# A change to a kernel

A Trainium2 kernel in Tile. Each change is traced through the code before it is run; then its result is given, and at the end why.

## The inputs

From the reference program:

~~~python
D_MODEL = 1024
BATCH = 1
SEQ = 1024
DEPTH = 2
CHUNK = 64
Q_BLOCK = 128
HEAD_DIM = 64
NEG_INF = -1e30
LN_EPS = 1e-5
RMS_EPS = 1e-6
MLA_HEADS = 8
MLA_Q_RANK = 384
MLA_KV_RANK = 256
MLA_NOPE = 64
MLA_ROPE = 32
MLA_V = 64
ROPE_THETA = 10000.0
SWA_HEADS = 8
SWA_KV_HEADS = 2
SWA_WINDOW = 128
SWA_LEFT_CHUNKS = SWA_WINDOW // CHUNK
FOX_HEADS = 8
CK_HEADS = 8
CK_LEFT_CHUNKS = 8
REL_MAX = 256
REL_TABLE = REL_MAX + CHUNK
D_FF = -(-8 * D_MODEL // (3 * 256)) * 256
DEEPNORM_ALPHA = (2 * DEPTH) ** 0.25
DEEPNORM_BETA = (8 * DEPTH) ** -0.25
AB_SPLITS = (MLA_Q_RANK, MLA_KV_RANK, MLA_ROPE, SWA_HEADS * HEAD_DIM, SWA_KV_HEADS * HEAD_DIM, SWA_KV_HEADS * HEAD_DIM)
CD_SPLITS = (FOX_HEADS * HEAD_DIM,) * 3 + (FOX_HEADS,) + (CK_HEADS * HEAD_DIM,) * 3
AB_MIX = MLA_HEADS * MLA_V + SWA_HEADS * HEAD_DIM
CD_MIX = (FOX_HEADS + CK_HEADS) * HEAD_DIM
kernel_name = 'hybrid_chunk_causal_mla_swa_fox_relpos_deepnorm'
_drawn_inputs = setup_inputs
def setup_inputs(seed: int = 0) -> dict:
    key = jax.random.key(seed)
    ks = jax.random.split(key, 20)
    ne, no = (DEPTH + 1) // 2, DEPTH // 2
    f32 = jnp.float32
    def normal(k, shape, scale):
        return jax.random.normal(k, shape, f32) * scale
    def gain(k, shape):
        return 1.0 + normal(k, shape, 0.02)
    return {
        'x': normal(ks[0], (BATCH, SEQ, D_MODEL), 1.0),
        'ab_w_in': normal(ks[1], (ne, D_MODEL, sum(AB_SPLITS)), D_MODEL ** -0.5),
        'ab_q_norm': gain(ks[2], (ne, MLA_Q_RANK)),
        'ab_w_uq': normal(ks[3], (ne, MLA_Q_RANK, MLA_HEADS * (MLA_NOPE + MLA_ROPE)), MLA_Q_RANK ** -0.5),
        'ab_kv_norm': gain(ks[4], (ne, MLA_KV_RANK)),
        'ab_w_ukv': normal(ks[5], (ne, MLA_KV_RANK, MLA_HEADS * (MLA_NOPE + MLA_V)), MLA_KV_RANK ** -0.5),
        'ab_sinks': normal(ks[6], (ne, SWA_HEADS), 0.5),
        'ab_w_out': normal(ks[7], (ne, AB_MIX, D_MODEL), DEEPNORM_BETA * AB_MIX ** -0.5),
        'cd_w_in': normal(ks[8], (no, D_MODEL, sum(CD_SPLITS)), D_MODEL ** -0.5),
        'cd_b_forget': jax.random.uniform(ks[9], (no, FOX_HEADS), dtype=f32, minval=1.0, maxval=5.0),
        'cd_rel_bias': normal(ks[10], (no, REL_TABLE, CK_HEADS), 0.2),
        'cd_w_out': normal(ks[11], (no, CD_MIX, D_MODEL), DEEPNORM_BETA * CD_MIX ** -0.5),
        'ln1_g': gain(ks[12], (DEPTH, D_MODEL)),
        'ln1_b': normal(ks[13], (DEPTH, D_MODEL), 0.02),
        'ffn_w_gate': normal(ks[14], (DEPTH, D_MODEL, D_FF), D_MODEL ** -0.5),
        'ffn_w_up': normal(ks[15], (DEPTH, D_MODEL, D_FF), D_MODEL ** -0.5),
        'ffn_w_down': normal(ks[16], (DEPTH, D_FF, D_MODEL), DEEPNORM_BETA * D_FF ** -0.5),
        'ln2_g': gain(ks[17], (DEPTH, D_MODEL)),
        'ln2_b': normal(ks[18], (DEPTH, D_MODEL), 0.02),
    }
def setup_inputs(seed=0):
    import zlib
    import numpy as np
    out = dict(_drawn_inputs(seed))
    spreads = {}
    factors = {'ab_q_norm': 8.0, 'ab_kv_norm': 8.0, 'ab_sinks': 74.785, 'cd_rel_bias': 8.0}
    for name, (base, spread) in spreads.items():
        noise = np.random.default_rng([zlib.crc32(name.encode()), seed]).standard_normal(out[name].shape)
        drawn = base * np.exp(spread * noise) if base else spread * noise
        out[name] = jnp.asarray(drawn.astype(out[name].dtype))
    for name, factor in factors.items():
        out[name] = (out[name] * factor).astype(out[name].dtype)
    return out
~~~

## The kernel

This version passes the check below. Parts that the changes do not touch are left out, as marked.

~~~python
import math
from contextlib import ExitStack
import numpy as np
import concourse.bass as bass
import concourse.tile as tile
from concourse import mybir
from concourse.masks import make_identity
from concourse._compat import with_exitstack
F32 = mybir.dt.float32
F32R = mybir.dt.float32r
AF = mybir.ActivationFunctionType
ALU = mybir.AluOpType
PSUM = bass.MemoryType.PSUM
DRAM = bass.MemoryType.DRAM
S = 1024
D = 1024
P = 128
KT = D // P
TT = S // P
HD = 64
FF = 2816
NF = FF // P
ALPHA = 4.0 ** 0.25
LN_EPS = 1e-5
RMS_EPS = 1e-6
NEG = -1e30
WC = 512
CFG = dict(gp=29, wrp=3, whp=5, sp=3, hp=3, bp=2, tp=2, pd=3, ps=2, pt=2, pv=1)
def fv(ap):
    return ap.bitcast(F32)
class Core:
    def __init__(self, ctx, tc):
        self.nc = nc = tc.nc
        self.tc = tc
        pool = lambda name, bufs, **kw: ctx.enter_context(tc.tile_pool(name=name, bufs=bufs, **kw))
        self.cp = pool("cp", 1)
        self.gp = pool("gp", CFG["gp"])
        self.wrp = pool("wrp", CFG["wrp"])
        self.whp = pool("whp", CFG["whp"])
        self.sp = pool("sp", CFG["sp"])
        self.hp = pool("hp", CFG["hp"])
        self.bp = pool("bp", CFG["bp"])
# ... lines 43 to 46 left out
        self.pd = pool("pd", CFG["pd"], space=PSUM)
        self.ps = pool("ps", CFG["ps"], space=PSUM)
        self.pt = pool("pt", CFG["pt"], space=PSUM)
# ... lines 50 to 52 left out
        self.ident = self.cp.tile([P, P], F32, name="ident")
        make_identity(nc, self.ident)
        self.mhalf = self.cp.tile([P, 1], F32, name="mhalf")
        nc.gpsimd.memset(self.mhalf, -0.5)
    def nm(self, s):
        self.n += 1
        return f"{s}_{self.n}"
    def g(self, dt=F32R):
        return self.gp.tile([P, 1024], dt, tag="g", name=self.nm("g"))
    def h(self):
        return self.hp.tile([P, 2, 1024], F32R, tag="h", name=self.nm("h"))
    def halves(self):
        h = self.h()
        return h[:, 0, :], h[:, 1, :]
    def s(self):
        return self.sp.tile([P, 1024], F32, tag="s", name=self.nm("s"))
    def t(self, tag="t"):
        return self.tp.tile([P, 512], F32, tag=tag, bufs=3 if tag == "dt" else 2, name=self.nm("t"))
    def b(self):
        return self.bp.tile([P, 1024], F32, tag="b", name=self.nm("b"))
    def m(self, w=1, tag="m"):
        return self.mp.tile([P, 8], F32, tag=tag, name=self.nm("m"))[:, 0:w]
    def psd(self):
        return self.pd.tile([P, 512], F32, tag="d", name=self.nm("pd"))
    def pss(self):
        return self.ps.tile([P, 512], F32, tag="s", name=self.nm("ps"))
    def pst(self):
        return self.pt.tile([P, 512], F32, tag="t", name=self.nm("pt"))
    def psv(self):
        return self.pv.tile([P, 512], F32, tag="v", name=self.nm("pv"))
    def split(self, hi, lo, src):
        self.nc.scalar.copy(hi, src)
        self.nc.vector.tensor_tensor(lo, src, fv(hi), op=ALU.subtract)
    def weight(self, src, cols, hl=None):
        raw = self.wrp.tile([P, WC], F32, tag="wr", name=self.nm("wr"))[:, 0:cols]
        if hl is None:
            hl = self.whp.tile([P, 2, WC], F32R, tag="wh", name=self.nm("wh"))
        hl = hl[:, :, 0:cols]
        self.nc.sync.dma_start(raw, src)
        if self.wpool:
            self.nc.scalar.copy(hl[:, 0, :], raw)
            self.nc.gpsimd.tensor_tensor(hl[:, 1, :], raw, fv(hl[:, 0, :]), op=ALU.subtract)
        else:
            self.split(hl[:, 0, :], hl[:, 1, :], raw)
        return hl
    def ftile(self, src, tile=lambda: None):
        return [self.weight(src[i], 512, tile()) for i in range(2)]
    def mm3(self, out, stat, mov, first, last):
        for i, (a, c) in enumerate(((0, 0), (0, 1), (1, 0))):
            self.nc.tensor.matmul(out, stat[a], mov[c], start=first and i == 0, stop=last and i == 2)
    def fproj(self, ws, xt, half):
        out = self.psd()
        for k in range(KT):
            hl = ws[k // 4]
            c = (k % 4) * P
            self.mm3(out, (hl[:, 0, c : c + P], hl[:, 1, c : c + P]), self.feat(xt, k, half), k == 0, k == KT - 1)
        return out
    def load_row_bcast(self, ap):
        t = self.b()
        self.nc.sync.dma_start(t, ap.partition_broadcast(P))
        return t
    def rstd(self, var, eps):
        r = self.m()
        self.nc.gpsimd.tensor_scalar(r, var, 1.0, eps, op0=ALU.mult, op1=ALU.add)
        r2 = self.m(1, "r2")
        self.nc.gpsimd.tensor_tensor(r2, r, self.mhalf, op=ALU.pow)
        return r2
    def ln_stats(self, y):
        nc = self.nc
        st = self.stp.tile([P, 2, 6], F32, tag="st", name=self.nm("st"))
        for i in range(2):
            nc.vector.bn_stats(st[:, i, :], y[:, i * 512 : i * 512 + 512])
        mv = self.m(2, "mv")
        nc.vector.bn_aggr(mv, st)
        return mv, self.rstd(mv[:, 1:2], LN_EPS)
    def ln_scale(self, y, stats, g):
        nc = self.nc
        mv, r = stats
        nm = self.m(1, "nm")
        nc.vector.scalar_tensor_tensor(nm, mv[:, 0:1], -1.0, r, op0=ALU.mult, op1=ALU.mult)
        nc.scalar.activation(y, y, AF.Identity, bias=nm, scale=r)
        nc.gpsimd.tensor_tensor(y, y, g, op=ALU.mult)
    def ln_turn(self, y, xt, tt):
        nc = self.nc
        for q in range(2):
            p = self.pst()
            for k in range(4):
                c = (q * 4 + k) * P
                nc.tensor.transpose(p[:, k * P : k * P + P], y[:, c : c + P], self.ident)
            o = slice(tt % 4 * P, tt % 4 * P + P)
            for k in range(2):
                hi, lo = (x[q * 2 + k][tt // 4][:, :, o] for x in xt)
                self.split(hi, lo, p[:, k * 256 : k * 256 + 256].rearrange("p (k c) -> p k c", k=2))
    def ln_pipe(self, y, g, b, xt, done):
        st = {}
        nc = self.nc
        n = TT if xt is not None else TT - 2
        def push(tt):
            if 0 <= tt - 1 < n:
                self.ln_scale(y[tt - 1], st[tt - 1], g)
            if tt < TT:
                st[tt] = self.ln_stats(y[tt])
            z = tt - 2
            if 0 <= z < TT:
                if z < n:
                    nc.vector.tensor_tensor(y[z], y[z], b, op=ALU.add)
                    done(z, y[z])
                if xt is not None:
                    self.ln_turn(y[z], xt, z)
            if n <= tt < TT:
                mv, r = st[tt]
                for op, s, row in ((ALU.subtract, mv[:, 0:1], g), (ALU.mult, r, b)):
                    for o in (slice(0, 512), slice(512, D)):
                        nc.vector.scalar_tensor_tensor(y[tt][:, o], y[tt][:, o], s, row[:, o], op0=op,
                                                       op1=ALU.mult if row is g else ALU.add)
                        if row is b:
                            done(tt, y[tt][:, o], o)
        return push
    def new_xt(self):
        return [[[self.g().rearrange("p (k c) -> p k c", k=2) for _ in range(2)] for _ in range(KT // 2)] for _ in range(2)]
    @staticmethod
    def feat(xt, k, half):
        return tuple(x[k // 2][half][:, k % 2, :] for x in xt)
    @staticmethod
    def feat_tt(xt, k, tt):
        o = slice(tt % 4 * P, tt % 4 * P + P)
        return tuple(x[k // 2][tt // 4][:, k % 2, o] for x in xt)
    def sums_x(self, xt):
        nc = self.nc
        r = []
        for l in range(2):
            b = lambda k, half: fv(xt[l][k][half])
            t = [(self.g() if 4 * l + i < 5 else self.s().bitcast(F32R)).rearrange("p (k c) -> p k c", k=2) for i in range(4)]
            for i, (x, z) in enumerate(((b(0, 1), b(0, 0)), (b(1, 1), fv(t[0])), (b(1, 1), b(0, 1)), (b(1, 0), fv(t[1])))):
                nc.gpsimd.tensor_tensor(t[i], x, z, op=ALU.subtract)
            r.append(t)
        return [(r[0][i], r[1][i]) for i in range(4)]
    def sums_w(self, wg, wu):
        nc = self.nc
        s = [x for _ in range(2) for x in self.b().bitcast(F32R).rearrange("p (s l c) -> s p l c", s=2, l=2)]
        k = lambda w, i: fv(w[0][:, :, i * 256 : i * 256 + 256])
        for i, (x, z, op) in enumerate(((k(wu, 0), k(wu, 1), ALU.add), (fv(s[0]), k(wg, 0), ALU.subtract),
                                        (k(wg, 0), k(wu, 0), ALU.subtract), (k(wg, 1), fv(s[1]), ALU.subtract))):
            nc.gpsimd.tensor_tensor(s[i], x, z, op=op)
        return s
    def cross(self, out, w, x, first, last):
        for i, (k, a) in enumerate(((0, 0), (0, 1), (1, 0), (1, 1))):
            self.nc.tensor.matmul(out, w[:, a, k * P : k * P + P], x[1 - a][:, k, :], start=first and i == 0, stop=last and i == 3)
    def gate_up(self, wg, wu, xt, xs):
        nc = self.nc
        ss = self.sums_w(wg, wu)
        blk = lambda w, i: w[0][:, :, i * 256 : i * 256 + 256]
        orig = lambda k, half: (xt[0][k][half], xt[1][k][half])
        def part(w, half, extra):
            p = self.psd()
            for k in range(KT):
                hl = w[k // 4]
                c = slice((k % 4) * P, (k % 4) * P + P)
                hi, lo = self.feat(xt, k, half)
                prods = ((0, hi),) if k < 4 else ((0, hi), (0, lo), (1, hi))
                for i, (a, x) in enumerate(prods):
                    nc.tensor.matmul(p, hl[:, a, c], x, start=k + i == 0, stop=extra is None and k == KT - 1 and i == 2)
            if extra is not None:
                self.cross(p, *extra, False, True)
            return p
        def single(p, w, x):
            self.cross(p, w, x, True, True)
            return p
        def add(x, z, tag):
            o = self.t(tag)
            nc.vector.tensor_tensor(o, x, z, op=ALU.add)
            return o
        def gated(g, u):
            nc.scalar.activation(g, g, AF.Silu)
            nc.vector.tensor_tensor(u, u, g, op=ALU.mult)
            return u
        m1 = self.t("dt")
        nc.scalar.copy(m1, single(self.psv(), blk(wg, 0), orig(0, 0)))
        g0 = add(part(wg, 0, (blk(wg, 1), orig(1, 0))), m1, "t")
        c21 = part(wu, 0, (blk(wu, 1), xs[3]))
        u2 = add(single(self.pst(), ss[1], xs[1]), m1, "dt")
        u3 = add(single(self.pst(), ss[2], xs[2]), u2, "dt")
        yield gated(g0, add(c21, u3, "o"))
        m5 = single(self.pst(), ss[0], xs[0])
        nc.vector.tensor_tensor(u2, m5, u2, op=ALU.add)
        nc.vector.tensor_tensor(u3, m5, u3, op=ALU.add)
        g1 = add(part(wg, 1, (ss[3], orig(1, 1))), u2, "t")
        yield gated(g1, add(part(wu, 1, None), u3, "o"))
    def swiglu_ln(self, xt, y, wgu, wd, lng, lnb, xt_next, done, open_ln):
        nc = self.nc
        xs = None
        cuts = list(range(0, NF - 4, 2)) + [NF - 4, NF]
        for c0, c1 in zip(cuts[:-1], cuts[1:]):
            hs, ds = [], []
            last = c1 == NF
            ws = {}
            plain = lambda f: f < 2 or f == NF - 1
            for f, half in [(f, half) for half in range(2) for f in (0, 1)] if c0 == 0 else [(f, half) for f in range(c0, c1) for half in range(2)]:
                if half == 0:
                    tile = (lambda: self.g().rearrange("p (l c) -> p l c", l=2)) if f == 1 else lambda: None
                    ws[f] = [self.ftile(wgu[2 * f + i], tile) for i in range(2)]
                    hs.append((self.g(), self.g()) if f == NF - 1 else self.halves())
                    if not plain(f):
                        gu = self.gate_up(*ws[f], xt, xs)
                h = hs[f - c0]
                o = slice(half * 512, half * 512 + 512)
                if plain(f):
                    pg = self.fproj(ws[f][0], xt, half)
                    sil = self.t()
                    nc.scalar.activation(sil, pg, AF.Silu)
                    pu = self.fproj(ws[f][1], xt, half)
                    hf = self.t("o")
                    nc.vector.tensor_tensor(hf, pu, sil, op=ALU.mult)
                else:
                    hf = next(gu)
                self.split(h[0][:, o], h[1][:, o], hf)
                if f == 0 and half == 0:
                    open_ln(TT)
                    open_ln(TT + 1)
            if c0 == 0:
                xs = self.sums_x(xt)
            if last:
                push = self.ln_pipe(y, self.load_row_bcast(lng), self.load_row_bcast(lnb), xt_next, done)
            for n in range(2):
                ds.append([self.weight(wd[f * P : f * P + P, n * 512 : n * 512 + 512], 512,
                                       self.g().rearrange("p (l c) -> p l c", l=2) if last and n == 1 and f >= NF - 3 else None)
                           for f in range(c0, c1)])
            for n, tt in [(n, tt) for tt in range(TT) for n in range(2)] if last else [(n, tt) for n in range(2) for tt in range(TT)]:
                o = slice(n * 512, n * 512 + 512)
                p = self.pss()
                for i in range(c1 - c0):
                    self.mm3(p, (hs[i][0][:, tt * P : tt * P + P], hs[i][1][:, tt * P : tt * P + P]),
                             (ds[n][i][:, 0], ds[n][i][:, 1]), i == 0, i == c1 - c0 - 1)
                if c0 == 0:
                    nc.vector.scalar_tensor_tensor(y[tt][:, o], y[tt][:, o], ALPHA, p, op0=ALU.mult, op1=ALU.add)
                else:
                    nc.vector.tensor_tensor(y[tt][:, o], p, y[tt][:, o], op=ALU.add)
                if last and n == 1:
                    push(tt)
        return push
class Row:
    def __init__(self, weight, pre, a, n, t, v, m):
        self.weight, self.pre, self.stages = weight, pre, (a, n, t, v, m)
def nop():
    pass
def chain(jobs):
    ready = jobs[0][0]()
    for i, (_, body) in enumerate(jobs):
        now, ready = ready, jobs[i + 1][0]() if i + 1 < len(jobs) else None
        yield from body(now)
def drain(gen):
    for _ in gen:
        pass
class Mixers(Core):
    def stream(self, groups):
        live = []
        def step(new, pump):
            if new is not None:
                live.insert(0, [new, 0])
                new.stages[0]()
            for age in (1, 2, 3, 4):
                if age == 2:
                    pump(0.5)
                for r in live:
                    if r[1] == age:
                        r[0].stages[age]()
            pump(1.0)
            for r in live:
                r[1] += 1
            while live and live[-1][1] > 4:
                live.pop()
        for make, fill, cost in groups:
            rows = make()
            total = sum(r.weight for r in rows)
            spent, due = [0.0], [0.0]
            def pump_to(x):
                while spent[0] < x:
                    c = next(fill, None)
                    if c is None:
                        spent[0] = float("inf")
                    else:
                        spent[0] += c
            for i, r in enumerate(rows):
                if i == 0:
                    r.pre()
                if i + 2 < len(rows):
                    rows[i + 2].pre()
                base, part = due[0], cost * r.weight / total
                step(r, lambda f: pump_to(base + part * f))
                due[0] = base + part
            if make is not groups[-1][0]:
                drain(fill)
        for _ in range(5):
            step(None, lambda f: None)
        drain(fill)
    def fproj_steps(self, ws, xt, half, nk, evac):
        out = self.psd()
        o = slice(half * 512, half * 512 + 512)
        for k in range(nk):
            hl = ws[k // 4]
            c = (k % 4) * P
            self.mm3(out, (hl[:, 0, c : c + P], hl[:, 1, c : c + P]), self.feat(xt, k, half), k == 0, k == nk - 1)
            if k % 2 == 1:
                yield 1.3
        evac(out, o)
        yield 0.0
    def tok_steps(self, xt, tt, ws, n, evac):
        p = self.psd()[:, 0:n]
        nk = len(ws)
        for k in range(nk):
            self.mm3(p, self.feat_tt(xt, k, tt), ws[k], k == 0, k == nk - 1)
            if k % 2 == 1:
                yield 6 * n / 2400.0
        evac(p, tt)
        yield 0.0
    def out_weights(self, wo, kts, j0, j1, tile):
        ws = []
        for j in range(j0, j1):
            n, k = j // 4, kts[j % 4]
            ws.append(self.weight(wo[k * P : k * P + P, n * 512 : n * 512 + 512], 512, tile().rearrange("p (l c) -> p l c", l=2)))
        return ws
    def out_proj(self, o_scr, x_src, ws, kts, y, push=None, more=None):
        nc = self.nc
        load = lambda tt: self.weight(o_scr[tt, :, kts[0] : kts[-1] + 1, :].rearrange("p k c -> p (k c)"), 512)
        nxt = load(0)
        if more is not None:
            ws = ws + more()
        for tt in range(TT):
            oh, nxt = nxt, load(tt + 1) if tt + 1 < TT else None
            if x_src is not None:
                nc.sync.dma_start(y[tt], x_src[tt * P : tt * P + P, :])
            for n in range(2):
                o = slice(n * 512, n * 512 + 512)
                p = self.psd()
                for i in range(4):
# ... lines 388 to 390 left out
                    if i % 2 == 1:
                        yield 1.3
                if x_src is not None:
                    nc.vector.scalar_tensor_tensor(y[tt][:, o], y[tt][:, o], ALPHA, p, op0=ALU.mult, op1=ALU.add)
                else:
                    nc.vector.tensor_tensor(y[tt][:, o], y[tt][:, o], p, op=ALU.add)
            if push is not None:
                push(tt)
    def attention_rows(self, pre, qk, bias, vt, scale, lo_kb, store):
        nc = self.nc
        rows = []
        for j in range(TT // 2):
            pair = {}
            for qi in range(2):
                rows.append(self.attention_row(pre if j + qi == 0 else nop, qk, bias, vt, scale, lo_kb, store, j, qi, pair))
        return rows
    def attention_row(self, pre, qk, bias, vt, scale, lo_kb, store, j, qi, pair):
        nc = self.nc
        i = 2 * j + qi
        first, last = lo_kb(2 * j), 2 * j + 1
        k0 = lo_kb(i)
        nkb = i - k0 + 1
        w = nkb * P
        st = {}
        def a():
            sb = st["s"] = self.s()
            cuts = [0, w] if w <= 512 else [0, ((nkb + 1) // 2) * P, w]
            m = -3.0e38
            for x, y in zip(cuts[:-1], cuts[1:]):
                p = self.pss()[:, 0 : y - x]
                qk(p, i, k0 * P + x, y - x)
# ... lines 422 to 429 left out
        def n():
            sb, rc = st["s"], self.m(1, "rc")
            nc.vector.reciprocal(rc, st["sm"])
            nc.gpsimd.tensor_scalar(sb[:, 0:w], sb[:, 0:w], rc, 1.0, op0=ALU.mult, op1=ALU.mult)
        def t():
            sb = st["s"]
            for g in range(first // 4, last // 4 + 1):
                if g not in pair:
                    pair[g] = self.h().rearrange("p l (k q) -> p l k q", q=256)
                b0, b1 = max(4 * g, k0), min(4 * g + 4, i + 1)
                z0, z1 = max(4 * g, first), min(4 * g + 4, last + 1)
                q = slice(qi * P, qi * P + P)
                for zz in ((z0, min(b0, z1)), (max(b1, z0), z1)):
                    if zz[1] > zz[0]:
                        nc.gpsimd.memset(fv(pair[g][:, :, zz[0] - 4 * g : zz[1] - 4 * g, q]), 0.0)
                if b1 <= b0:
                    continue
                tp = self.pst()
                for kb in range(b0, b1):
                    nc.tensor.transpose(tp[:, (kb - b0) * P : (kb - b0) * P + P],
                                        sb[:, (kb - k0) * P : (kb - k0) * P + P], self.ident)
                src = tp[:, 0 : (b1 - b0) * P].rearrange("p (k q) -> p k q", q=P)
                dst = slice(b0 - 4 * g, b1 - 4 * g)
                self.split(pair[g][:, 0, dst, q], pair[g][:, 1, dst, q], src)
        def v():
            pv = st["pv"] = self.psv()[:, 0:256]
            c = 0
            for kb in range(first, last + 1):
                for l in range(2):
                    nc.tensor.matmul(pv, vt(kb), pair[kb // 4][:, l, kb % 4, :], start=c == 0,
                                     stop=c == 2 * (last + 1 - first) - 1)
                    c += 1
        def m():
            self.merge(st["pv"], 256, lambda o: store(j * 256, o), scale != 1.0)
        return Row(1.0 + nkb, pre, a, n, t, v if qi else nop, m if qi else nop)
    def merge(self, pv, w, store, spare=False):
        t = self.t("t")
        self.nc.scalar.copy(t[0:HD, 0:w], pv[HD:P])
        o = self.t("o")
        if spare:
            self.nc.scalar.copy(o[0:HD, 0:w], pv[0:HD])
            self.nc.gpsimd.tensor_tensor(o[0:HD, 0:w], o[0:HD, 0:w], t[0:HD, 0:w], op=ALU.add)
        else:
            self.nc.vector.tensor_tensor(o[0:HD, 0:w], pv[0:HD], t[0:HD, 0:w], op=ALU.add)
        store(o[0:HD, 0:w])
    def o_dst(self, o_scr, kt, row, q0, nq):
        a = o_scr[q0 // P : q0 // P + nq // P, row : row + HD, kt, :]
        return a.rearrange("t p c -> p t c")
    def qk64(self, qt, ql, kt, r):
        nc = self.nc
        def f(p, i, c, w):
            q = slice(i * P, i * P + P)
            nc.tensor.matmul(p, qt[:, q], kt[:, c : c + w], start=True, stop=False)
            nc.tensor.matmul(p, ql[r : r + HD, q], kt[r : r + HD, c : c + w], start=False, stop=True)
        return f
    def pair_jobs(self, xt, wqk, i0, out, open_ln=None):
        nc = self.nc
        tiles = {}
        def q_evac(p, o):
            if "q" not in tiles:
                tiles["q"] = out["q"] = [self.g() for _ in range(3)]
            qa, qb, ql = tiles["q"]
            for t, r in ((qa, 0), (qb, HD)):
                nc.scalar.mul(t[r : r + HD, o], p[r : r + HD], 0.125)
                nc.sync.dma_start(fv(t[HD - r : P - r, o]), fv(t[r : r + HD, o]))
                nc.vector.scalar_tensor_tensor(ql[r : r + HD, o], p[r : r + HD], 0.125, fv(t[r : r + HD, o]),
                                               op0=ALU.mult, op1=ALU.subtract)
        def k_evac(p, o):
            if "k" not in tiles:
                tiles["k"] = out["k"] = [self.g() for _ in range(2)]
            for t, r in zip(tiles["k"], (0, HD)):
                nc.scalar.copy(t[r : r + HD, o], p[r : r + HD])
                nc.vector.tensor_tensor(t[HD - r : P - r, o], p[r : r + HD], fv(t[r : r + HD, o]), op=ALU.subtract)
        def body(evac):
            def f(ws):
                for half in range(2):
                    yield from self.fproj_steps(ws, xt, half, KT, evac)
            return f
        if open_ln is not None:
            def both(ws):
                for half in range(2):
                    yield from self.fproj_steps(ws[0], xt, half, KT, q_evac)
                    yield from self.fproj_steps(ws[1], xt, half, KT, k_evac)
                    if half == 0:
                        open_ln(TT)
                        open_ln(TT + 1)
            return [(lambda: (self.ftile(wqk[i0]), self.ftile(wqk[i0 + 1])), both)]
        return [(lambda: self.ftile(wqk[i0]), body(q_evac)), (lambda: self.ftile(wqk[i0 + 1]), body(k_evac))]
    def v_jobs(self, xt, load, out):
        def evac(p, tt):
            if tt % 4 == 0:
                for q in range(2):
                    out.setdefault(q, []).append(self.g().rearrange("p (t h d) -> p t h d", t=4, h=2))
            for q in range(2):
                t = out[q][tt // 4][:, tt % 4]
                self.split(t[:, :, 0:HD], t[:, :, HD:P], p[:, q * P : q * P + P].rearrange("p (h d) -> p h d", d=HD))
        def body(ws):
            for tt in range(TT):
                yield from self.tok_steps(xt, tt, ws, 256, evac)
        return [(load, body)]
    def v_weights(self, src, nchunk):
        ws = [self.weight(src[i], 512) for i in range(nchunk)]
        return [(w[:, 0, c : c + 256], w[:, 1, c : c + 256]) for w in ws for c in (0, 256)]
    def mixer_cd(self, xt, wqk, wv, wf, bf, relb, o_scr, c_scr, out_early, open_ln):
# ... lines 534 to 536 left out
        def proj(n):
            jobs = []
            if n % 2 == 0:
                g = n // 2
                jobs += self.v_jobs(xt, lambda: self.v_weights(wv[g * 4 : g * 4 + 4], 4), vs[g])
            return self.pair_jobs(xt, wqk, 2 * n, qk[n], open_ln if n == 0 else None) + jobs
        def gate(w):
            st["cq"] = self.forget_gate(xt, w, bf, c_scr)
            yield 0.0
        first = proj(0)
        drain(chain(first[:1] + [(lambda: self.weight(wf, 64), gate)] + first[1:]))
        def make(n):
            def rows():
                typ, pair = n // 4, n % 4
                r = []
                for hh in range(2):
                    head = pair * 2 + hh
                    bt = {}
                    if typ == 0:
                        def pre(bt=bt, head=head):
                            bt[0] = self.b()
                            nc.sync.dma_start(bt[0], c_scr[head : head + 1, :].partition_broadcast(P))
                        bias = self.fox_bias(bt, st["cq"], head)
                        lo = lambda i: 0
                    else:
                        def pre(bt=bt, head=head):
                            bt[0] = self.b()
                            nc.sync.dma_start(bt[0][:, 0:640], relb[head])
                            nc.gpsimd.memset(bt[0][0:HD, 576:640], NEG)
                            nc.gpsimd.memset(bt[0][HD:P, 0:HD], NEG)
                        bias = lambda i, c, w, rest, bt=bt: bt[0][:, 640 - rest : 640 - rest + w]
                        lo = lambda i: max(0, i - 4)
                    vt = lambda kb, v=vs[n // 2][pair % 2], hh=hh: v[kb // 4][:, kb % 4, hh, :]
                    dst = lambda q0, o, kt=typ * 4 + pair, hh=hh: nc.sync.dma_start(
                        self.o_dst(o_scr, kt, hh * HD, q0, 256), o.rearrange("p (t c) -> p t c", c=P))
                    r += self.attention_rows(pre, self.qk64(qk[n]["q"][hh], qk[n]["q"][2], qk[n]["k"][hh], hh * HD),
                                             bias, vt, 1.0, lo, dst)
                return r
            return rows
        cost = lambda n: 34.0 if n == 7 else 20.8 + (20.8 if n % 2 == 1 else 0.0)
        self.stream([(make(n), chain(proj(n + 1)) if n < 7 else out_early(), cost(n)) for n in range(8)])
    def fox_bias(self, bt, cq, head):
        nc = self.nc
        def f(i, c, w, rest):
            t = self.t("dt")[:, 0:w]
            if c + w < (i + 1) * P:
                nc.scalar.activation(t, bt[0][:, c : c + w], AF.Identity, bias=cq[:, i, head : head + 1], scale=-1.0)
            else:
                nc.gpsimd.tensor_scalar(t, bt[0][:, c : c + w], -1.0, cq[:, i, head : head + 1], op0=ALU.mult, op1=ALU.add)
                nc.gpsimd.affine_select(out=t[:, w - P : w], in_=t[:, w - P : w], pattern=[[-1, P]],
                                        compare_op=ALU.is_ge, fill=NEG, base=0, channel_multiplier=1)
            return t
        return f
    def forget_gate(self, xt, w, bf, c_scr):
        nc = self.nc
        z = self.cp.tile([P, 8, 8], F32, name="fz")
        bfb = self.cp.tile([P, 8], F32, name="bfb")
        nc.sync.dma_start(bfb, bf.partition_broadcast(P))
        fT = self.s()
        for half in range(2):
# ... lines 597 to 601 left out
        for tt in range(TT):
            nc.tensor.transpose(t[:, tt * 8 : tt * 8 + 8], fT[0:8, tt * P : tt * P + P], self.ident[0:8, 0:8])
        nc.vector.tensor_tensor(z, t[:, 0:64].rearrange("p (t h) -> p t h", h=8),
                                bfb.unsqueeze(1).to_broadcast([P, 8, 8]), op=ALU.add)
        zf = z.rearrange("p t h -> p (t h)")
        mn, u, tq = (self.t(x)[:, 0:64] for x in ("t", "o", "dt"))
        nc.vector.tensor_scalar(mn, zf, 0.0, 1.0, op0=ALU.min, op1=ALU.mult)
        nc.vector.scalar_tensor_tensor(u, mn, 2.0, zf, op0=ALU.mult, op1=ALU.subtract)
        nc.scalar.activation(u, u, AF.Exp)
        nc.vector.tensor_scalar(tq, u, 1.0, 2.0, op0=ALU.mult, op1=ALU.add)
        r = self.cp.tile([P, 64], F32, name="fr")
# ... lines 613 to 615 left out
        acc = self.cp.tile([P, 64], F32, name="facc")
        nc.gpsimd.memset(acc, 1.0 / 19)
        for n in (17, 15, 13, 11, 9, 7, 5, 3, 1):
            nc.vector.tensor_tensor(acc, acc, tq, op=ALU.mult)
# ... lines 620 to 623 left out
        for half in range(2):
            p = self.pst()
            for i in range(4):
                nc.tensor.transpose(p[0:8, i * P : i * P + P], z[:, half * 4 + i, :], self.ident)
            nc.scalar.copy(lf[0:8, half * 512 : half * 512 + 512], p[0:8])
        ones = self.s()
        nc.gpsimd.memset(ones[0:8], 1.0)
        cT = self.s()
        nc.vector.tensor_tensor_scan(cT[0:8], ones[0:8], lf[0:8], 0.0, op0=ALU.mult, op1=ALU.add)
        nc.sync.dma_start(c_scr, cT[0:8])
        cq = self.cp.tile([P, 8, 8], F32, name="cq")
        t = self.pst()
        for tt in range(TT):
            nc.tensor.transpose(t[:, tt * 8 : tt * 8 + 8], cT[0:8, tt * P : tt * P + P], self.ident[0:8, 0:8])
        nc.vector.tensor_copy(cq, t[:, 0:64].rearrange("p (t h) -> p t h", h=8))
        return cq
    def swa_kv(self, xt, wqs, sinks, w):
        nc = self.nc
        sk = self.cp.tile([P, 8], F32, name="sk")
        nc.sync.dma_start(sk, sinks.partition_broadcast(P))
        nsk = self.cp.tile([P, 8], F32, name="nsk")
        nc.vector.tensor_scalar(nsk, sk, -1.0, 1.0, op0=ALU.mult, op1=ALU.mult)
        kk, kl = [self.g() for _ in range(2)], self.g()
        for half in range(2):
            o = slice(half * 512, half * 512 + 512)
            p = self.fproj(w, xt, half)
            for v in range(2):
                r = slice(v * HD, v * HD + HD)
                nc.scalar.copy(kk[v][r, o], p[r])
                nc.scalar.copy(kk[v][HD - v * HD : P - v * HD, o], p[r])
                nc.vector.tensor_tensor(kl[r, o], p[r], fv(kk[v][r, o]), op=ALU.subtract)
        w = self.ftile(wqs[1])
        vf = self.s()
        for half in range(2):
            nc.scalar.copy(vf[:, half * 512 : half * 512 + 512], self.fproj(w, xt, half))
        vs = [self.g().rearrange("p (t d) -> p t d", d=P) for _ in range(2)]
        for q in range(2):
            t = self.pst()
            for i in range(4):
                c = (q * 4 + i) * P
                nc.tensor.transpose(t[:, i * P : i * P + P], vf[:, c : c + P], self.ident)
            tv = t.rearrange("p (t d) -> p t d", d=P)
            for v in range(2):
# ... lines 667 to 669 left out
    def swa_q_jobs(self, g, xt, wqs, out):
        nc = self.nc
        hr, lr = slice(g * HD, g * HD + HD), slice(HD - g * HD, P - g * HD)
        def evac(pr):
            def f(p, o):
                if len(out) < 2 * pr + 2:
                    out.extend(self.g() for _ in range(2))
                for z in range(2):
                    t = out[pr * 2 + z]
                    pz = p[z * HD : z * HD + HD]
                    nc.scalar.mul(t[hr, o], pz, 0.125)
                    nc.vector.scalar_tensor_tensor(t[lr, o], pz, 0.125, fv(t[hr, o]), op0=ALU.mult, op1=ALU.subtract)
            return f
        def body(pr):
            def f(ws):
                for half in range(2):
                    yield from self.fproj_steps(ws, xt, half, KT, evac(pr))
            return f
        return [(lambda pr=pr: self.ftile(wqs[2 + g * 2 + pr]), body(pr)) for pr in range(2)]
    def swa_rows(self, g, qs, swab, o_scr):
        bt = {}
        def pre():
            bt[0] = self.b().rearrange("p (h k) -> p h k", k=256)
            self.nc.sync.dma_start(bt[0], swab[g])
        return [self.swa_row(g, i, qs, bt, pre if i == 0 else nop, o_scr) for i in range(TT)]
    def swa_row(self, g, i, qs, bt, pre, o_scr):
# ... lines 696 to 704 left out
        def a():
            sb = st["s"] = self.s().rearrange("p (h k) -> p h k", k=256)
            mx = self.m(4, "mx")
            for hp in range(2):
                p = self.pss().rearrange("p (h k) -> p h k", k=256)
                for z in range(2):
                    h = hp * 2 + z
                    nc.tensor.matmul(p[:, z, 0:kw], qs[h][:, q], kk[g][:, ks], start=True, stop=False)
                    nc.tensor.matmul(p[:, z, 0:kw], qs[h][zr, q], kl[zr, ks], start=False, stop=True)
                for z in range(2):
                    h = hp * 2 + z
# ... lines 716 to 725 left out
        def n():
            sb, es, sm, rc = st["s"], st["es"], st["sm"], self.m(4, "rc")
            nc.vector.tensor_tensor(sm, sm, es, op=ALU.add)
            nc.vector.reciprocal(rc, sm)
            for h in range(4):
                nc.gpsimd.tensor_scalar(sb[:, h, 0:kw], sb[:, h, 0:kw], rc[:, h : h + 1], 1.0, op0=ALU.mult, op1=ALU.mult)
        def t():
            sb = st["s"]
            pt = st["pt"] = self.h().rearrange("p l (k c) -> p l k c", c=512)
            for kb in range(nkb):
                tp = self.pst()
                for h in range(4):
                    nc.tensor.transpose(tp[:, h * P : h * P + P], sb[:, h, kb * P : kb * P + P], self.ident)
                self.split(pt[:, 0, kb, :], pt[:, 1, kb, :], tp)
        def v():
            pv = st["pv"] = self.psv()
            for kb in range(nkb):
                for l in range(2):
                    nc.tensor.matmul(pv, vs[g][:, k0 + kb, :], st["pt"][:, l, kb, :],
                                     start=kb + l == 0, stop=kb == nkb - 1 and l == 1)
        def m():
            def store(o):
                ov = o.rearrange("d (a b q) -> d b a q", a=2, b=2)
                for par in range(2):
                    nc.sync.dma_start(o_scr[i, par * HD : par * HD + HD, 4 + g * 2 : 6 + g * 2, :], ov[:, par])
            self.merge(st["pv"], 512, store)
        return Row(1.0, pre, a, n, t, v, m)
    def latent_jobs(self, xt, wcq, wkv, rope_t, cq_scr, kv_scr, kr_scr):
        nc = self.nc
        tab = self.cp.tile([P, 2, 8, 16], F32, name="ropet")
        nc.sync.dma_start(tab, rope_t)
        def weights(src, cols):
            hl = [self.weight(src[k], cols, None if k < 4 else self.g().rearrange("p (l c) -> p l c", l=2)) for k in range(KT)]
            return [(w[:, 0], w[:, 1]) for w in hl]
        def kv_evac(p, tt):
            kp = self.t("dt")
            nc.gpsimd.memset(kp[:, 0:P], 0.0)
            x1, x2 = p[:, 256:272], p[:, 272:288]
            cs, sn = tab[:, 0, tt, :], tab[:, 1, tt, :]
            a = lambda i: kp[:, 128 + i * 16 : 144 + i * 16]
            for i, (x, f) in enumerate(((x1, cs), (x2, sn), (x1, sn), (x2, cs))):
                nc.vector.tensor_tensor(a(i), x, f, op=ALU.mult)
            for dst in (16, 64):
                nc.vector.tensor_tensor(kp[:, dst : dst + 16], a(0), a(1), op=ALU.subtract)
                nc.vector.tensor_tensor(kp[:, dst + 32 : dst + 48], a(2), a(3), op=ALU.add)
            self.rms_store(p[:, 0:256], 256, kv_scr[tt])
            pend.append((kp, tt))
            if len(pend) > 1:
                kr_out()
        def kr_out():
            kp, tt = pend.pop(0)
            t = self.pst()[:, 0:P]
            nc.tensor.transpose(t, kp[:, 0:P], self.ident)
            kt = self.t("o").bitcast(F32R).rearrange("p (l c) -> p l c", l=2)[:, :, 0:P]
            self.split(kt[:, 0], kt[:, 1], t)
            for l in range(2):
                nc.sync.dma_start(kr_scr[l, :, tt * P : tt * P + P], fv(kt[:, l]))
        pend = []
        def cq_body(ws):
            for tt in range(TT):
                yield from self.tok_steps(xt, tt, ws, 384, lambda p, tt: self.rms_store(p, 384, cq_scr[tt]))
        def kv_body(ws):
            for tt in range(TT):
                yield from self.tok_steps(xt, tt, ws, 288, kv_evac)
            kr_out()
        return [(lambda: weights(wcq, 384), cq_body), (lambda: weights(wkv, 288), kv_body)]
    def rms_store(self, p, n, dst):
        nc = self.nc
        c = self.t("dt")[:, 0:n]
        ss = self.m(1, "ss")
        nc.scalar.activation(c, p, AF.Square, accum_out=ss)
        r = self.m()
        nc.gpsimd.tensor_scalar(r, ss, 1.0 / n, RMS_EPS, op0=ALU.mult, op1=ALU.add)
        r2 = self.m(1, "r2")
        nc.gpsimd.tensor_tensor(r2, r, self.mhalf, op=ALU.pow)
        nc.vector.tensor_scalar(c, p, r2, 1.0, op0=ALU.mult, op1=ALU.mult)
        nc.sync.dma_start(dst, c)
    def mla(self, cq_scr, kv_scr, kr_scr, qr_scr, gains, wuq, wuk, wuv, rope_f, o_scr):
        nc = self.nc
        gn = self.cp.tile([P, 5], F32, name="gains")
        nc.sync.dma_start(gn, gains)
        zb = self.cp.tile([P, 640], F32, name="zb")
        nc.gpsimd.memset(zb, 0.0)
        nc.gpsimd.memset(zb[0:HD, 576:640], NEG)
        qk, vs = [{} for _ in range(4)], [{} for _ in range(2)]
        st = {}
        def prep():
# ... lines 813 to 817 left out
            for tt in range(TT):
# ... lines 819 to 821 left out
                for ct, n, off in ((cqt, 3, 0), (ckt, 2, 3)):
                    t = self.psd()
                    for k in range(n):
                        nc.tensor.transpose(t[:, k * P : k * P + P], c[:, (off + k) * P : (off + k + 1) * P], self.ident)
                    for k in range(n):
                        gk = gn[:, off + k : off + k + 1]
                        tk = t[:, k * P : k * P + P]
                        hi, lo = self.feat_tt(ct, k, tt)
                        nc.scalar.mul(hi, tk, gk)
                        nc.vector.scalar_tensor_tensor(lo, tk, gk, fv(hi), op0=ALU.mult, op1=ALU.subtract)
                    yield 0.11 * n
            cs, sn = self.g(F32), self.g(F32)
# ... lines 834 to 836 left out
            for half in range(2):
                pp = []
                for i in range(2):
                    yield from self.fproj_steps(w[i], cqt, half, 3, lambda p, o: pp.append(p))
                o = slice(half * 512, half * 512 + 512)
                for r, (a, b, op) in enumerate(((cs, sn, ALU.subtract), (sn, cs, ALU.add))):
                    uv = self.g(F32)
                    u, v = uv[:, 0:512], uv[:, 512:1024]
# ... lines 845 to 849 left out
                    for l in range(2):
                        nc.sync.dma_start(qr_scr[l, r, :, o], fv(hl[:, l * 512 : l * 512 + 512]))
        def pair_jobs(n):
            def body(key, nk, rope):
                def f(w):
                    ct = st["c" + key]
                    dst = qk[n][key] = [[self.g() for _ in range(2)] for _ in range(2)]
                    rope(dst)
                    def evac(p, o):
                        for z in range(2):
                            r = slice(z * HD, z * HD + HD)
                            self.split(dst[z][0][r, o], dst[z][1][r, o], p[r])
                    for half in range(2):
                        yield from self.fproj_steps([w], ct, half, nk, evac)
                return f
            def q_rope(d):
                for l in range(2):
                    for r in range(2):
                        src = qr_scr[l, r, n * 32 : n * 32 + 32, :]
                        nc.sync.dma_start(fv(d[0][l][HD + r * 32 : HD + r * 32 + 32, :]), src)
                        nc.sync.dma_start(fv(d[1][l][r * 32 : r * 32 + 32, :]), src)
            def k_rope(d):
                for l in range(2):
                    nc.sync.dma_start(fv(d[0][l][HD:P, :]), kr_scr[l, HD:P, :])
                    nc.sync.dma_start(fv(d[1][l][0:HD, :]), kr_scr[l, 0:HD, :])
            jobs = [(lambda: self.weight(wuq[n], 384), body("q", 3, q_rope)), (lambda: self.weight(wuk[n], 256), body("k", 2, k_rope))]
            if n % 2 == 0:
                g = n // 2
                def v_body(ws):
                    return self.v_jobs(st["ck"], None, vs[g])[0][1](ws)
                jobs.append((lambda: self.v_weights(wuv[g : g + 1], 1), v_body))
            return jobs
        def make(n):
            def rows():
                r = []
                for hh in range(2):
                    def f(p, i, c, w, q=qk[n]["q"][hh], k=qk[n]["k"][hh]):
                        self.mm3(p, (q[0][:, i * P : i * P + P], q[1][:, i * P : i * P + P]),
                                 (k[0][:, c : c + w], k[1][:, c : c + w]), True, True)
                    bias = lambda i, c, w, rest: zb[:, 640 - w : 640] if rest == w else zb[:, 0:w]
                    vt = lambda kb, v=vs[n // 2][n % 2], hh=hh: v[kb // 4][:, kb % 4, hh, :]
                    dst = lambda q0, o, hh=hh: nc.sync.dma_start(self.o_dst(o_scr, n, hh * HD, q0, 256),
                                                                 o.rearrange("p (t c) -> p t c", c=P))
                    r += self.attention_rows(nop, f, bias, vt, 96.0 ** -0.5, lambda i: 0, dst)
                return r
            return rows
        return prep, pair_jobs, make
    def mixer_ab(self, xt, w0, a, scr, o_scr, out_early):
# ... lines 898 to 903 left out
        def fill0():
            yield from chain(self.latent_jobs(xt, a["ab_cq"], a["ab_kv"], a["rope_t"], cq_scr, kv_scr, kr_scr)
                             + self.swa_q_jobs(1, xt, a["ab_f"], q1))
        def fill1():
            yield from prep()
            yield from chain(pair_jobs(0))
        groups = [(lambda: self.swa_rows(0, q0, a["swab"], o_scr), fill0(), 76.0),
                  (lambda: self.swa_rows(1, q1, a["swab"], o_scr), fill1(), 38.0)]
        for n in range(4):
            groups.append((make(n), chain(pair_jobs(n + 1)) if n < 3 else out_early(), (13.0, 18.2, 13.0, 34.0)[n]))
        self.stream(groups)
@with_exitstack
def tile_hybrid_trunk(ctx, tc, x, xT, ab_f, ab_cq, ab_kv, uq, uk, uv, gains, sinks, ab_wo, cd_f, cd_v, cd_wf, bf, relb, cd_wo,
# ... lines 917 to 919 left out
    scr = lambda name, shape: c.dp.tile(shape, F32, name=name)
    xt = c.new_xt()
    a = dict(ab_f=ab_f, ab_cq=ab_cq, ab_kv=ab_kv, uq=uq, uk=uk, uv=uv, gains=gains, sinks=sinks, swab=swab, rope_t=rope_t, rope_f=rope_f)
    w0 = c.ftile(ab_f[0])
    for half in range(2):
# ... lines 925 to 932 left out
    for layer in range(layers):
# ... lines 934 to 938 left out
        def out_early(y=y, o_scr=o_scr, x_src=x_src, wo=wo, early=early, late=late, late_ws=late_ws):
            y[:] = [c.g(F32) for _ in range(TT)]
            yield from c.out_proj(o_scr, x_src, c.out_weights(wo, early, 0, 8, c.g), early, y)
            late_ws.extend(c.out_weights(wo, late, 0, 5, c.g))
# ... lines 943 to 946 left out
        xt = c.new_xt()
# ... lines 948 to 957 left out
        open_ln = c.swiglu_ln(xt, y, wgu[layer], wd[layer], ln2g[layer], ln2b[layer], nxt, done, push)
        x_src = None if nxt is None else x_scr
        xt = nxt
    open_ln(TT)
    open_ln(TT + 1)
def _ftiles(w):
    k, f = w.shape
    n = max(1, k // 512)
    return w.reshape(n, k // P // n, P, f // P, P).transpose(3, 0, 2, 1, 4).reshape(f // P, n, P, k // n)
def _rows(w, per):
    k, f = w.shape
    return w.reshape(k // P // per, per, P, f).transpose(0, 2, 1, 3).reshape(k // P // per, P, per * f)
def _layout(i):
# ... lines 971 to 1002 left out
    for n in ("ln1_g", "ln1_b", "ln2_g", "ln2_b"):
        r[n.replace("_", "")] = a[n][:, None, :]
    r["wgu"] = np.stack([np.stack([_ftiles(a["ffn_w_gate"][l]), _ftiles(a["ffn_w_up"][l])], 1).reshape(2 * NF, 2, P, 512) for l in range(2)])
    r["wd"] = a["ffn_w_down"]
    d = 128 + np.arange(P)[:, None] - np.arange(256)[None, :]
    sl = np.exp2(-np.arange(1, 9, dtype=f32)).astype(f32)
    bias = -sl[:, None, None] * np.abs(d).astype(f32)
    rr, ss = np.arange(P)[:, None], np.arange(256)[None, :]
    ok = np.where(rr < 64, ss < 192, ss >= 64)
    bias = np.where(ok, bias, f32(NEG)).astype(f32)
    r["swab"] = bias.reshape(2, 4, P, 256).transpose(0, 2, 1, 3)
# ... lines 1014 to 1017 left out
    r["rope_f"] = np.stack([np.tile(t.T, (8, 1)) for t in (cos, sin)])
    return r
_ARGS = ["x", "xT", "ab_f", "ab_cq", "ab_kv", "uq", "uk", "uv", "gains", "sinks", "ab_wo", "cd_f", "cd_v", "cd_wf", "bf", "relb",
         "cd_wo", "ln1g", "ln1b", "wgu", "wd", "ln2g", "ln2b", "swab", "rope_t", "rope_f"]
def kernel(**inputs):
# ... lines 1023 to 1027 left out
    for name in _ARGS:
        v = np.ascontiguousarray(lay[name])
        arrays[f"in_{name}"] = v
        args.append(nc.dram_tensor(f"in_{name}", v.shape, mybir.dt.from_np(v.dtype), kind="ExternalInput").ap())
    args.append(nc.dram_tensor("out_x", (S, D), F32, kind="ExternalOutput").ap())
# ... lines 1033 to 1037 left out
~~~

## The check

Each version is built for the chip and then run in the instruction-level simulator with its race detector on. The run must end, and the outputs must be finite and agree with the reference within bounds. A version can fail by a data race, a semaphore race, a deadlock, NaN or inf, wrong values, a read of memory that it has not written, or a refusal by the build. The simulator fills memory that was never written with NaN and refuses most reads of bytes that still belong to an earlier tile. Tile gives a tile its slot at its first write; tiles of one tag take their slots in the order in which the code first writes them, while other ready work may be reordered; a deadlock over slots is found when the kernel is built.

## Change 1, to the kernel above

~~~diff
--- before.py
+++ after.py
@@ -186,30 +186,40 @@
             for i, (x, z) in enumerate(((b(0, 1), b(0, 0)), (b(1, 1), fv(t[0])), (b(1, 1), b(0, 1)), (b(1, 0), fv(t[1])))):
                 nc.gpsimd.tensor_tensor(t[i], x, z, op=ALU.subtract)
             r.append(t)
-        return [(r[0][i], r[1][i]) for i in range(4)]
-    def sums_w(self, wg, wu):
+        t = [x for u in self.halves() for x in u.rearrange("p (k c) -> k p c", k=2)]
+        b = lambda k, half: fv(xt[1][2][half][:, k, :])
+        for i, (x, z) in enumerate(((b(0, 1), b(0, 0)), (b(1, 1), fv(t[0])), (b(1, 1), b(0, 1)), (b(1, 0), fv(t[1])))):
+            nc.gpsimd.tensor_tensor(t[i], x, z, op=ALU.subtract)
+        return [(r[0][i], r[1][i], t[i]) for i in range(4)]
+    def sums_w(self, wg, wu, more):
         nc = self.nc
         s = [x for _ in range(2) for x in self.b().bitcast(F32R).rearrange("p (s l c) -> s p l c", s=2, l=2)]
+        t = list(self.g()[:, 0:512].rearrange("p (s c) -> s p c", s=4)) if more else [None] * 4
         k = lambda w, i: fv(w[0][:, :, i * 256 : i * 256 + 256])
-        for i, (x, z, op) in enumerate(((k(wu, 0), k(wu, 1), ALU.add), (fv(s[0]), k(wg, 0), ALU.subtract),
-                                        (k(wg, 0), k(wu, 0), ALU.subtract), (k(wg, 1), fv(s[1]), ALU.subtract))):
-            nc.gpsimd.tensor_tensor(s[i], x, z, op=op)
-        return s
+        h = lambda w, i: fv(w[1][:, 0, i * P : i * P + P])
+        for r, k in ((s, k), (t, h))[0 : 1 + more]:
+            for i, (x, z, op) in enumerate(((k(wu, 0), k(wu, 1), ALU.add), (fv(r[0]), k(wg, 0), ALU.subtract),
+                                            (k(wg, 0), k(wu, 0), ALU.subtract), (k(wg, 1), fv(r[1]), ALU.subtract))):
+                nc.gpsimd.tensor_tensor(r[i], x, z, op=op)
+        return list(zip(s, t))
     def cross(self, out, w, x, first, last):
-        for i, (k, a) in enumerate(((0, 0), (0, 1), (1, 0), (1, 1))):
-            self.nc.tensor.matmul(out, w[:, a, k * P : k * P + P], x[1 - a][:, k, :], start=first and i == 0, stop=last and i == 3)
-    def gate_up(self, wg, wu, xt, xs):
-        nc = self.nc
-        ss = self.sums_w(wg, wu)
-        blk = lambda w, i: w[0][:, :, i * 256 : i * 256 + 256]
-        orig = lambda k, half: (xt[0][k][half], xt[1][k][half])
+        prods = [(w[0][:, a, k * P : k * P + P], x[1 - a][:, k, :]) for k in range(2) for a in range(2)]
+        if w[1] is not None:
+            prods.append((w[1], x[2]))
+        for i, (a, b) in enumerate(prods):
+            self.nc.tensor.matmul(out, a, b, start=first and i == 0, stop=last and i == len(prods) - 1)
+    def gate_up(self, wg, wu, xt, xs, more):
+        nc = self.nc
+        ss = self.sums_w(wg, wu, more)
+        blk = lambda w, i: (w[0][:, :, i * 256 : i * 256 + 256], w[1][:, 0, i * P : i * P + P] if more else None)
+        orig = lambda k, half: (xt[0][k][half], xt[1][k][half], xt[1][2][half][:, k, :])
         def part(w, half, extra):
             p = self.psd()
             for k in range(KT):
                 hl = w[k // 4]
                 c = slice((k % 4) * P, (k % 4) * P + P)
                 hi, lo = self.feat(xt, k, half)
-                prods = ((0, hi),) if k < 4 else ((0, hi), (0, lo), (1, hi))
+                prods = ((0, hi),) if k < 4 else ((0, hi), (1, hi)) if more and k < 6 else ((0, hi), (1, hi), (0, lo))
                 for i, (a, x) in enumerate(prods):
                     nc.tensor.matmul(p, hl[:, a, c], x, start=k + i == 0, stop=extra is None and k == KT - 1 and i == 2)
             if extra is not None:
@@ -253,7 +263,7 @@
                     ws[f] = [self.ftile(wgu[2 * f + i], tile) for i in range(2)]
                     hs.append((self.g(), self.g()) if f == NF - 1 else self.halves())
                     if not plain(f):
-                        gu = self.gate_up(*ws[f], xt, xs)
+                        gu = self.gate_up(*ws[f], xt, xs, f < NF - 2)
                 h = hs[f - c0]
                 o = slice(half * 512, half * 512 + 512)
                 if plain(f):
~~~

### Trace

1. The hunks, in diff order.
 - `sums_x`: one extra `self.halves()` (pool `hp`, tag "h", 3 slots of [P, 2, 1024]) cut into four [P, 512] tiles, with four GpSimd subtracts from `xt[1][2][half][:, k, :]`. The return becomes four triples.
 - `sums_w`: a parameter `more`. If it is true, one extra `self.g()` (pool `gp`, tag "g", 29 slots of [P, 1024]) has columns 0:512 cut into four [P, 128] tiles, with four more GpSimd operations. The return becomes pairs.
 - `cross`: the weight is now a pair and the data a triple. A fifth matmul is added when `w[1]` is not None.
 - `gate_up`: `blk` and `orig` return the wider tuples. In `part`, k = 4 and 5 lose `(0, lo)` when `more`, and the other products are reordered.
 - `swiglu_ln`: passes `f < NF - 2`, that is f < 20.
 CFG is in no hunk, so `gp=29`, `hp=3`, `bp=2` and `sp=3` stand.

2. `sums_x` names and shapes. `self.halves()` gives two [P, 1024] views, and `rearrange("p (k c) -> k p c", k=2)` gives two [P, 512] tiles from each, four in all. `b(k, half)` is the low part of feature tile 2, that is features 4 and 5 for k = 0 and 1. The list r already holds the earlier two lists, so rebinding `t` loses nothing. t[0] is written at i = 0 and read at i = 1; t[1] is written at i = 1 and read at i = 3. All operands are SBUF, which GpSimd may use. Closed.

3. `sums_w` names. In `for r, k in ((s, k), (t, h))[0 : 1 + more]`, the tuple is evaluated before k is rebound, so the first trip uses the old lambda and the second uses `h`. Neither lambda body names k. With `more` False the slice has one entry, and `zip(s, [None] * 4)` gives pairs with None. For `t`, r[0] and r[1] are written before `fv(r[0])` and `fv(r[1])` read them. `w[1]` is the second chunk of the weight, k = 4 to 7, and `i * P` for i = 0, 1 picks its high parts for k = 4 and 5. Closed.

4. Is the arithmetic still the same sum? The seven products are bilinear, so adding one contraction block to every product keeps the scheme correct. m1 adds w_hi(4)·x_lo(4) at half 0. `blk(wg, 1)` with `orig(1, 0)` adds w_hi(5)·x_lo(5) at half 0. The `ss` and `xs` entries have the same sign pattern as the older blocks. `part` drops exactly `(0, lo)` for k = 4, 5 and keeps `(1, hi)`. The values agree.

5. Do the accumulation flags still open and close each group? In `part`, start is set at k + i = 0. With `extra` None, stop is at k = 7, i = 2, and k = 7 still has three products. In `cross` the last index is `len(prods) - 1`, 4 with the fifth product and 3 without. The Trainium skill's PSUM page requires the first matmul of a group to carry the clearing flag; `single` passes first=True, and `part` opens its own bank before `cross(p, *extra, False, True)`. Closed.

6. f = 20 has `more` False. `blk` then gives None as second entry, and `ss` has None too, so `w[1] is not None` is false everywhere and x[2] is not read. `part` takes three products for k = 4 to 7. Consistent.

7. Does the extra "h" tile fit in three slots? In group 0, f = 0 and f = 1 hold two and `sums_x` takes the third. In the groups from 2 to 16, two `hs` tiles and the `xs` tile make three; the previous pair's last reads, in its down projection, come earlier in code. In the last group f = 18, 19, 20 take an "h" each, while f = 21 takes `(self.g(), self.g())`. The `xs` tile is last read at f = 19, half 1. The f = 20 tile is first written after that, at `self.split(h[0][:, o], ...)` behind f = 20's first yield. Three live at most. Closed by `f < NF - 2`.

8. Does the extra "g" tile fit in 29 slots? Tiles that are live in code order when f = 2 first runs `sums_w`:
 - `xt` from `new_xt`: 2 levels × 4 feature pairs × 2 halves = 16.
 - `y` from `y[:] = [c.g(F32) for _ in range(TT)]`: 8.
 - `xs` from `self.g() if 4 * l + i < 5`: l = 0 gives 4, and l = 1 with i = 0 gives 1, so 5. The other three go to `s`, filling sp = 3.
 The total is 16 + 8 + 5 = 29, all slots. The four "g" weight tiles of f = 1 finish with `fproj` in group 0, before `sums_x`, and leave 28 − 4 = 24 plus the 5.
 The added `self.g()[:, 0:512]` is a thirtieth.

9. Could one of the 29 be finished early? Of `xt`, low tile 0 at half 1 is not read by `orig` (only (0,0), (1,0), (1,1) are used). But f = 21 is plain, and `self.fproj(ws[f][0], xt, half)` reads `feat(xt, k, half)`, high and low, for all eight k and both halves. All 16 therefore live to f = 21. Each `y[tt]` is read and written by every group's down projection and then by `ln_pipe`. Each of the five `xs` tiles in "g" is read by the products of every `gate_up`: the high list and low entry 0 enter through `x[1 - a]` with xs[0] to xs[3], used up to f = 20. None ends before f = 20.
 Lines between the first normalisation and `swiglu_ln` are left out. The printed lines make `y` of "g" tiles and pass `y` and `xt` on, so the count rests on printed code.

10. Does the count agree with the passing code? Before the change the middle groups hold 24 + 5 = 29, exactly `gp=29`. At the end, f = 21's two `self.g()` and the three `wd` weights for f >= 19 with n = 1 are five, taking the five places that `xs` gives back. The constant is resolved: there was no spare slot in the middle.

11. What follows at f = 2. The first write into the new tile is the GpSimd add `r[0]` of the second trip. It needs a slot, and the earliest release comes from an `xs` tile whose last reader is the f = 20 work. That work uses `self.t`, `psd` and `h` slots that are freed only after f = 2 ends. Within f = 2, `single(self.pst(), ss[1], xs[1])` itself reads `t[1]` from the new tile, so its `pst` slot cannot be released before the new tile is written, and the later work that reads the `xs` tiles waits behind such slots. The wait is circular. Reordering ready work does not help, since tiles of the tag are first written in code order and no holder of a slot can finish.

12. Remaining place: the "b" pool. `sums_w` still takes two per f, as `self.b()` did before, and the fifth product adds no PSUM tile. Nothing further there.

13. Weighing. The algebra, flags, shapes and the "h" pool all close. The one fault is certain on every schedule: tag "g" needs thirty live tiles with 29 slots from f = 2 of the first layer. The forecast is that the build finds a deadlock over slots before any value is computed.

Verdict before the run: it deadlocks (chance of passing: 4 in 100).

### Result

The version deadlocked.

~~~text
DeadlockException: Deadlock detected!
Tile g_1541_6759 (needed by I-6764, InstTensorTensor from kernel.py::203) is waiting for a slot of tag 'g' of pool 'gp' (bufs=29); all of that tag's slots are held by g_1090_4751, g_1091_4752, g_1092_4753, g_1093_4754, g_1094_4755, g_1095_4756, g_1096_4757, g_1097_4758, g_1335_5729, g_1336_5730, g_1337_5731, g_1338_5732, g_1339_5733, g_1340_5734, g_1341_5735, g_1342_5736, g_1343_5737, g_1344_5738, g_1345_5739, g_1346_5740, g_1347_5741, g_1348_5742, g_1349_5743, g_1350_5744, g_1497_6567, g_1498_6568, g_1499_6569, g_1500_6570, g_1501_6575.
Tile pt_1552_6840 (needed by I-6841, InstMatmult from kernel.py::210) is waiting for a slot of tag 't' of pool 'pt' (bufs=2); all of that tag's slots are held by pt_1547_6818, pt_1549_6826.
Tile wh_1564_6907 (needed by I-6909, InstTensorCopy from kernel.py::93) is waiting for a slot of tag 'wh' of pool 'whp' (bufs=5); all of that tag's slots are held by wh_1533_6742, wh_1537_6752, wh_1558_6892, wh_1560_6897, wh_1562_6902.
Tile wr_1588_7056 (needed by I-7058, InstDMACopy from kernel.py::91) is waiting for a slot of tag 'wr' of pool 'wrp' (bufs=3); all of that tag's slots are held by wr_1563_6906, wr_1584_7046, wr_1586_7051.
Tile pd_1571_6931 (needed by I-6932, InstMatmult from kernel.py::224) is waiting for a slot of tag 'd' of pool 'pd' (bufs=3); all of that tag's slots are held by pd_1546_6798, pd_1553_6848, pd_1555_6870.
Tile b_1567_6913 (needed by I-6917, InstTensorTensor from kernel.py::203) is waiting for a slot of tag 'b' of pool 'bp' (bufs=2); all of that tag's slots are held by b_1539_6757, b_1566_6912.
If the tiles on a line above must be live at the same time, raise bufs= for their tag or give some of them another tag.
  line 1043, in kernel: with tile.TileContext(nc, schedule_with_timeline_sim=True) as tc:
~~~

## Trying a fix

Steps 8 and 11 found this: `g_1541_6759`, needed at line 203, is the thirtieth "g" tile against `bufs=29`. The added weight sums fill only 512 columns, so tag "o", whose tiles have that width, can carry them without enlarging `gp`.

~~~diff
--- before.py
+++ after.py
@@ -195,5 +195,5 @@
         nc = self.nc
         s = [x for _ in range(2) for x in self.b().bitcast(F32R).rearrange("p (s l c) -> s p l c", s=2, l=2)]
-        t = list(self.g()[:, 0:512].rearrange("p (s c) -> s p c", s=4)) if more else [None] * 4
+        t = list(self.t("o").bitcast(F32R).rearrange("p (s c) -> s p c", s=4)) if more else [None] * 4
         k = lambda w, i: fv(w[0][:, :, i * 256 : i * 256 + 256])
         h = lambda w, i: fv(w[1][:, 0, i * P : i * P + P])
~~~

The middle groups return to 29 "g" tiles and SBUF use is unchanged. The new risk is tag "o" with two slots: the sums hold one until `ss[3]` is read at half 1, and the two gated outputs share the other, since half 0's `split` precedes half 1's output in code. The next f reuses slots whose readers come earlier. The third "h" tile fits as traced, so a hidden second fault is the smaller doubt. Chance of passing: 90 in 100.

The patched version passed the check.

The pass confirms that the thirtieth "g" tile was the only fault the check finds, and that the third "h" tile and the changed products hold; the patched version was not run on a chip. The patch cures the fault and keeps every added product. Its cost is that the sums occupy one of two "o" slots until `ss[3]` is read. A larger `gp` is another place only if SBUF has room.

## Why change 1 failed

A tile takes its slot at its first write, and the build stops when every slot of the tag is held by a tile whose release waits on that write. The rule comes from the message and the check's text. Before the change the middle groups filled tag "g" exactly, and `sums_w` drew only on pool "b", so no later write had to find a "g" slot there.

On a chip. The build stops while the instructions are being ordered, so no program exists and nothing reaches a chip.

The trace in hindsight. The forecast was right. Steps 8 and 9 decided it and hold: the count of `xt`, `y` and `xs`, and the finding that no holder ends early. Step 9 noted left-out lines before `swiglu_ln`; the holder list agrees with the count from the printed ones. The failing run stopped before it could test the steps on algebra, flags and the "h" pool. The patched version changes only the pool and tag of the added weight sums, and its pass supports those steps.

To carry over. When a change adds one tile to a tag, count every tile of that tag live at that first write, including long-lived ones such as `xt`, `y` and `xs`, against its `bufs`. If the count exceeds it, ask whether any holder can be released without the new tile.
